# A change to a kernel

A Trainium2 kernel in Tile for eight cores. Each change is traced through the code before it is run; then its result is given, and at the end why.

## The inputs

From the reference program:

~~~python
D_MODEL = 2048
BATCH = 1
SEQ = 256
DEPTH = 1
HEAD_DIM = 128
N_HEADS = D_MODEL // HEAD_DIM
N_HEADS_SB = N_HEADS // 2
N_HEADS_DIL = N_HEADS - N_HEADS_SB
D_SB = N_HEADS_SB * HEAD_DIM
D_DIL = N_HEADS_DIL * HEAD_DIM
QKV_WIDTH = 3 * (D_SB + D_DIL)
DILATED_BRANCHES = ((128, 1), (512, 4), (2048, 16))
QUERY_BLOCK = 128
D_FF = 5504
CONV_WIDTH = 3
ROPE_THETA = 10000.0
RMS_EPS = 1e-6
kernel_name = 'hybrid_stickbreaking_dilated_convffn_layer'
_drawn_inputs = setup_float32
def setup_float32(seed: int = 0) -> dict:
    key = jax.random.key(0)
    ks = jax.random.split(key, 16)
    f32 = jnp.float32
    def gain(k, n):
        return 1.0 + 0.05 * jax.random.normal(k, (DEPTH, n), f32)
    return {
        'x': jax.random.normal(ks[0], (BATCH, SEQ, D_MODEL), f32),
        'pre_mix_gain': gain(ks[1], D_MODEL),
        'post_mix_gain': gain(ks[2], D_MODEL),
        'pre_ffn_gain': gain(ks[3], D_MODEL),
        'post_ffn_gain': gain(ks[4], D_MODEL),
        'w_in': jax.random.normal(ks[5], (DEPTH, D_MODEL, QKV_WIDTH), f32) * D_MODEL ** -0.5,
        'sb_out_gain': gain(ks[6], D_SB),
        'dil_out_gain': gain(ks[7], D_DIL),
        'w_out': jax.random.normal(ks[8], (DEPTH, D_SB + D_DIL, D_MODEL), f32) * (D_SB + D_DIL) ** -0.5,
        'w_up': jax.random.normal(ks[9], (DEPTH, D_MODEL, 2 * D_FF), f32) * D_MODEL ** -0.5,
        'conv_w': jax.random.normal(ks[10], (DEPTH, CONV_WIDTH, 2 * D_FF), f32) * CONV_WIDTH ** -0.5,
        'conv_b': 0.02 * jax.random.normal(ks[11], (DEPTH, 2 * D_FF), f32),
        'w_down': jax.random.normal(ks[12], (DEPTH, D_FF, D_MODEL), f32) * D_FF ** -0.5,
    }
def setup_float32(seed=0):
    import zlib
    import numpy as np
    out = dict(_drawn_inputs(seed))
    spreads = {}
    factors = {'conv_b': 3.435}
    for name, (base, spread) in spreads.items():
        noise = np.random.default_rng([zlib.crc32(name.encode()), seed]).standard_normal(out[name].shape)
        drawn = base * np.exp(spread * noise) if base else spread * noise
        out[name] = __import__('jax').numpy.asarray(drawn.astype(out[name].dtype))
    for name, factor in factors.items():
        out[name] = (out[name] * factor).astype(out[name].dtype)
    return out
def setup_inputs():
    return {k: jnp.asarray(v).astype(jnp.bfloat16) for k, v in setup_float32(0).items()}
~~~

## The kernel

This version passes the check below.

~~~python
import math
import numpy as np
import concourse.bass as bass
from concourse import mybir
BF = mybir.dt.bfloat16
F32 = mybir.dt.float32
I32 = mybir.dt.int32
ACT = mybir.ActivationFunctionType
ALU = mybir.AluOpType
AX = mybir.AxisListType
D = 2048
FF = 5504
FL = FF // 8
EPS = 1e-6
NEG = -1e30
CORES = ("core_a", "core_b", "hbm")
def input_shard_spec():
    return {
        "w_out": (None, None, CORES),
        "w_down": (None, None, CORES),
    }
def _bf16(a):
    import ml_dtypes
    return np.asarray(a, dtype=np.float32).astype(ml_dtypes.bfloat16)
def _constants():
    i = np.arange(128)
    kk, qq = i[:, None], i[None, :]
    def dil_count(d):
        ok = d >= 0
        return (ok & (d <= 128)).astype(int) + (ok & (d % 4 == 0)) + (ok & (d % 16 == 0))
    hi = np.zeros((2, 128, 2, 128), np.float32)
    lo = np.zeros((2, 128, 2, 128), np.float32)
    for b, d in enumerate([qq + 128 - kk, qq - kk]):
        hi[0, :, b] = np.where(d > 0, 0.0, NEG)
        c = dil_count(d)
        lg = np.where(c > 0, np.log(np.maximum(c, 1)), NEG).astype(np.float32)
        h = _bf16(lg).astype(np.float32)
        hi[1, :, b] = h
        lo[1, :, b] = np.where(c > 0, lg - h, 0.0)
    tri = np.where(kk >= qq, -1.0, 0.0)
    ones = np.ones((128, 1), np.float32)
    inv = 10000.0 ** (-np.arange(0, 128, 2, dtype=np.float32) / np.float32(128))
    ang = np.arange(256, dtype=np.float32)[None, :] * inv.astype(np.float32)[:, None]
    cos = np.concatenate([np.cos(ang), np.cos(ang)], 0)
    sin = np.concatenate([np.sin(ang), np.sin(ang)], 0)
    rot = np.zeros((128, 128), np.float32)
    for d in range(64):
        rot[d + 64, d] = -1.0
        rot[d, d + 64] = 1.0
    s = 128.0 ** -0.25
    per = []
    for t in range(2):
        sb, dl = float(t == 0), float(t == 1)
        per.append(np.concatenate([
            (cos if t else np.ones_like(cos)) * s, (sin if t else np.zeros_like(sin)) * s, rot, ones * sb, ones * dl,
            hi[t].reshape(128, 256), lo[t].reshape(128, 256), tri * sb,
        ], 1))
    per = np.stack([per[r // 4] for r in range(8)])
    return _bf16(per), _bf16(np.eye(128))
def kernel(tc, ins, outs):
    nc = tc.nc
    out = outs[0]
    per_np, eye_np = _constants()
    per_d = nc.inline_tensor(per_np, name="per_core_tables")
    eye_d = nc.inline_tensor(eye_np, name="eye_table")
    WP = per_np.shape[2]
    sp, dve, act, pe, pool = nc.sync, nc.vector, nc.scalar, nc.tensor, nc.gpsimd
    from contextlib import ExitStack
    with ExitStack() as st:
        sb = st.enter_context(tc.sbuf_pool(name="sb", bufs=1))
        ps = st.enter_context(tc.psum_pool(name="ps", bufs=1))
        def T(shape, dt, name, tag=None):
            return sb.tile(shape, dt, name=name, **({"tag": tag} if tag else {}))
        def PS(shape, dt, name, bank):
            return ps.tile(shape, dt, name=name, tag=f"bank{bank}")
        HV = range(2)
        og = [T([128, 2, 8, 128], BF, f"og{h}") for h in HV]
        mg = [T([128, 8, 256], BF, f"mg{h}") for h in HV]
        sg1 = [T([8, 128], F32, f"sga{h}") for h in HV]
        sg2 = [T([8, 256], F32, f"sgb{h}") for h in HV]
        yg = [[T([128, 8, 256], BF, f"yg{h}{p}") for p in range(3)] for h in HV]
        fg = [T([128, 8, 256], BF, f"fg{h}") for h in HV]
        tg = [T([128, 8, 2], F32, f"tg{h}") for h in HV]
        xg = [b[:].rearrange("p i r t -> p (i r t)").rearrange("p (r c) -> p r c", r=8) for b in og]
        shared_bufs = og + mg + sg1 + sg2 + yg[0] + yg[1] + fg + tg
        cc = st.enter_context(tc.collective(
            replica_groups=[list(range(8))], shared_outs=[b[:] for b in shared_bufs], sems=len(shared_bufs) + 6))
        sems = iter(cc.sems)
        def gather(dst, mine, rows=False):
            dst = dst[:]
            s = next(sems)
            inc = cc.remote_dma_broadcast_einops(dst, mine, remote_sem=s,
                                                 repeat="R p f -> S (R p) f" if rows else "R p f -> S p R f")
            trigger = cc.last_trigger
            cc.wait_inc(s, inc, acquire=[dst])
            return trigger
        eye = T([128, 128], BF, "eye")
        rowsA = T([40, 128], BF, "rowsA")
        act.dma_start(out=eye[:], in_=eye_d[:, :])
        act.dma_start(out=rowsA[0:16, :], in_=ins["pre_mix_gain"].rearrange("o (k p) -> (o k) p", p=128))
        act.dma_start(out=rowsA[16:32, :], in_=ins["pre_ffn_gain"].rearrange("o (k p) -> (o k) p", p=128))
        act.preload_act_table_set("natural_log_exp_and_others")
        x = ins["x"][0]
        xs = T([128, 2, 2048], BF, "xs", tag="xs")
        for c in range(4):
            sp.dma_start(out=xs[:, :, c * 512:(c + 1) * 512], in_=x.rearrange("(h p) c -> p h c", p=128)[:, :, c * 512:(c + 1) * 512])
        pid = sp.partition_id()
        c256 = pid * 256
        w_in = ins["w_in"][0].rearrange("(k p) c -> p k c", p=128)
        woff = (pid % 4) * 256 + (pid // 4) * 3072
        hoff = (pid % 4) * 256
        win = [T([128, 4, 3, 256], BF, f"win{k}", tag=f"w{k}") for k in range(4)]
        def load_win(kc, g):
            return sp.dma_start(out=win[kc][:, :, g, :], in_=w_in[:, kc * 4:kc * 4 + 4, bass.ds(woff + g * 1024, 256)])
        tab = T([128, WP], BF, "tab")
        per_r = per_d[bass.ds(pid, 1), :, :].rearrange("o p w -> (o p) w")
        for kc in range(4):
            for g in range(2):
                load_win(kc, g)
        sp.dma_start(out=tab[:, 0:642], in_=per_r[:, 0:642])
        load_win(0, 2)
        sp.dma_start(out=tab[:, 642:], in_=per_r[:, 642:])
        bulk = [load_win(kc, 2) for kc in range(1, 4)]
        for row, name, off in ((32, "post_mix_gain", c256), (34, "pre_ffn_gain", c256), (36, "sb_out_gain", hoff), (38, "dil_out_gain", hoff)):
            sp.dma_start(out=rowsA[row:row + 2, :], in_=ins[name][:, bass.ds(off, 256)].rearrange("o (k p) -> (o k) p", p=128))
        xo = T([128, 2, 256], BF, "xo")
        bulk.append(sp.dma_start(out=xo[:], in_=x.rearrange("(h p) c -> p h c", p=128)[:, :, bass.ds(c256, 256)]))
        def sync_after(i, j, why):
            tc.add_manual_dep(i.ins, j.ins.name, mybir.DependencyInfo(mybir.DependencyClass.Sync, mybir.DependencyReason.DATA), reason=why)
        def paced(depth=5, **kw):
            i = sp.dma_start(**kw)
            if len(bulk) >= depth:
                sync_after(i, bulk[-depth], "pace bulk loads")
            bulk.append(i)
            return i
        wo = T([128, 16, 256], BF, "wo", tag="xs")
        w_o = ins["w_out"][0].rearrange("(k p) c -> p k c", p=128)
        for i in range(4):
            paced(out=wo[:, i * 4:i * 4 + 4], in_=w_o[:, i * 4:i * 4 + 4])
        g3b = T([128, 256], BF, "g3b")
        sp.dma_start(out=g3b[:], in_=ins["post_ffn_gain"][:, bass.ds(c256, 256)].to_broadcast([128, 256]))
        rowsB = T([8, FL], BF, "rowsB")
        cw, cb = ins["conv_w"][0], ins["conv_b"]
        fo = pid * FL
        for g in range(2):
            o = fo + g * FF
            sp.dma_start(out=rowsB[g * 4:g * 4 + 3, :], in_=cw[:, bass.ds(o, FL)])
            sp.dma_start(out=rowsB[g * 4 + 3:g * 4 + 4, :], in_=cb[:, bass.ds(o, FL)])
        w_up = ins["w_up"][0].rearrange("(k p) c -> p k c", p=128)
        wuA = [T([128, 8, 752], BF, f"wuA{i}") for i in range(2)]
        wuB = [T([128, 8, 624], BF, f"wuB{i}") for i in range(2)]
        w_up_loads = []
        for grp in (((wuA, 0, 0, 0, 320), (wuB, 0, 1, 0, 256)), ((wuB, 256, 0, 320, 688),), ((wuA, 320, 1, 256, 688),)):
            for i in range(2):
                for dst, o, g, a, b in grp:
                    for k0 in range(0, 8, 2):
                        w_up_loads.append(paced(out=dst[i][:, k0:k0 + 2, o:o + b - a], in_=w_up[:, i * 8 + k0:i * 8 + k0 + 2, bass.ds(fo + g * FF + a, b - a)]))
        wdt = [T([128, 12, 256], BF, f"wd{i}", tag=f"w{i}") for i in range(4)]
        w_dn = ins["w_down"][0].rearrange("(r f) c -> f r c", r=8)
        tiles = [(0, 128), (128, 256), (320, 448), (448, 576), (576, 688), (256, 320)]
        for j in range(6):
            a, b = tiles[j]
            for r in range(0, 8, 4):
                i, e = divmod(j * 8 + r, 12)
                paced(depth=2, out=wdt[i][0:b - a, e:e + 4, :], in_=w_dn[a:b, r:r + 4])
        def wup(k, g, j):
            a, b = tiles[j]
            if j == 5:
                return wuA[k // 8][:, k % 8, 256:384]
            if g == 0:
                return wuA[k // 8][:, k % 8, a:b] if b <= 320 else wuB[k // 8][:, k % 8, a - 64:b - 64]
            return wuB[k // 8][:, k % 8, a:b] if b <= 256 else wuA[k // 8][:, k % 8, a + 64:b + 64]
        cosT, sinT, rotm, flags = tab[:, 0:256], tab[:, 256:512], tab[:, 512:640], tab[:, 640:642]
        m_hi, m_lo, tri = tab[:, 642:898], tab[:, 898:1154], tab[:, 1154:1282]
        E = mybir.EngineType
        st.enter_context(tc.manual_schedule(engines={E.PE, E.DVE, E.Activation, E.Pool}))
        warm = T([128, 512], BF, "warm")
        dve.memset(warm[:], 0.0)
        eyef = T([128, 128], F32, "eyef")
        ones256 = T([128, 256], BF, "ones256")
        pool.memset(ones256[:], 1.0)
        epsc = T([128, 1], F32, "epsc")
        pool.memset(epsc[:], EPS)
        onesm = T([128, 128], BF, "onesm")
        pool.memset(onesm[:], 1.0 / 128.0)
        ones8 = T([8, 128], F32, "ones8")
        pool.memset(ones8[:], 1.0)
        usA = [T([128, 2, 130], F32, f"usA{j}") for j in range(6)]
        for j in range(6):
            pool.memset(usA[j][:, :, 0:2], 0.0)
        ys = [[T([128, 2, 128], BF, f"ys{h}{p}") for p in range(3)] for h in HV]
        for h in HV:
            pool.memset(ys[h][2][:], 0.0)
        pool.tensor_copy(eyef[:], eye[:])
        def keep_warm(n, bank):
            w = PS([128, 512], F32, "wps", bank)
            for _ in range(n):
                pe.matmul(w[:], lhsT=warm[:, 0:128], rhs=warm[:], start=True, stop=True)
        keep_warm(7, 3)
        gA = T([128, 40], F32, "gA")
        hT = T([128, 16, 256], BF, "hT", tag="hT")
        x2T = T([128, 16, 256], BF, "x2T", tag="x2T")
        sxp = T([128, 2, 4], F32, "sxp")
        junk = T([128, 512], BF, "junk")
        qk = [PS([128, 4, 128], F32, f"qk{h}", h) for h in HV]
        ptx = []
        def x2_chunk(q):
            for kk in range(4):
                k = q * 4 + kk
                if q < 2:
                    act.activation(x2T[:, k, :], ptx[q][:, kk, :], ACT.Copy, scale=gA[:, 16 + k:17 + k])
                else:
                    dve.tensor_scalar(out=x2T[:, k, :], in0=ptx[q][:, kk, :], scalar1=gA[:, 16 + k:17 + k], scalar2=None, op0=ALU.mult)
        for q in range(4):
            ptx.append(PS([128, 4, 256], BF, f"ptx{q}", 4 + q))
            for h in HV:
                for kk in range(4):
                    k = q * 4 + kk
                    pe.transpose(ptx[q][:, kk, h * 128:(h + 1) * 128], xs[:, h, k * 128:(k + 1) * 128], eye[:])
            if q == 0:
                pt = PS([128, 32], BF, "ptA", 2)
                pe.transpose(pt[:], rowsA[0:32, :], eye[0:32, 0:32])
                dve.tensor_copy(gA[:, 0:32], pt[:])
            for h in HV:
                act.activation(junk[:], xs[:, h, q * 512:(q + 1) * 512], ACT.Square, accum_out=sxp[:, h, q:q + 1])
            for kk in range(4):
                k = q * 4 + kk
                dve.tensor_scalar(out=hT[:, k, :], in0=ptx[q][:, kk, :], scalar1=gA[:, k:k + 1], scalar2=None, op0=ALU.mult)
        x2_chunk(0)
        def qk_mm(h, ks, gs=(0, 1)):
            for k in ks:
                for n in range(4):
                    i, g = divmod(n, 2)
                    if g not in gs:
                        continue
                    pe.matmul(qk[h][:, n, :], lhsT=win[k // 4][:, k % 4, g, i * 128:(i + 1) * 128], rhs=hT[:, k, h * 128:(h + 1) * 128],
                              start=(k == 0 and n == 0), stop=(k == 15 and n == 3))
        def v_mm(h, ks):
            for k in ks:
                pe.matmul(vp[h][:], lhsT=hT[:, k, h * 128:(h + 1) * 128], rhs=win[k // 4][:, k % 4, 2, :],
                          start=(k == 0), stop=(k == 15))
        sx = T([128, 2], F32, "sx")
        dve.reduce_sum(out=sx[:], in_=sxp[:], axis=AX.X)
        def rsqrt_mean(dst, src, tmp):
            act.activation(tmp, src, ACT.Ln, scale=1.0 / D, bias=epsc[:])
            return act.activation(dst, tmp, ACT.Exp, scale=-0.5)
        sxb = T([128, 256], F32, "sxb")
        r0b = T([128, 256], BF, "r0b")
        cosr = T([128, 256], BF, "cosr")
        sinr = T([128, 256], BF, "sinr")
        f32t = T([128, 256], F32, "f32t")
        keep_warm(3, 3)
        qk_mm(0, range(0, 4))
        qk_mm(1, range(0, 2))
        qk_mm(0, range(4, 8))
        spx = PS([128, 256], F32, "spx", 3)
        for h in HV:
            pe.matmul(spx[:, h * 128:(h + 1) * 128], lhsT=sx[:, h:h + 1].to_broadcast([128, 128]), rhs=eyef[:], start=True, stop=True)
        rsqrt_mean(r0b[:], spx[:], f32t[:])
        r0 = T([128, 2], F32, "r0")
        r0t = T([128, 2], F32, "r0t")
        qk_mm(0, range(8, 12))
        x2_chunk(1)
        x2_chunk(2)
        for g in range(2):
            qk_mm(0, range(12, 16), (g,))
        def each(name, shape, dt, tag=None):
            return [T(shape, dt, f"{name}{h}", tag=tag and f"{tag}{h}") for h in HV]
        q0, t1, t2 = each("q0_", [128, 4, 128], BF, "gl"), each("t1_", [128, 4, 128], BF, "ta"), each("t2_", [128, 4, 128], BF, "tb")
        qr = [T([128, 4, 128], BF, f"qr{h}") for h in HV]
        za, spl, P = ([T([128, 2, 1 + h, 128], dt, f"{n}{h}", tag=f"{n}{h}") for h in HV] for n, dt in (("za", F32), ("spl", BF), ("P", BF)))
        mx, dg, sq = each("mx", [128, 2], F32), each("dgm", [128, 2, 128], BF), each("sq", [128, 2, 2, 128], BF)
        d2, oT, vs = each("d2_", [128, 2, 128], F32), each("oT", [128, 2, 128], BF), each("vs", [128, 256], BF)
        TS = [slice(h * 128, (h + 1) * 128) for h in HV]
        isf = T([128, 2], F32, "isf")
        nall, ndil, dones, sones = (T([128, 128], BF, n) for n in ("nall", "ndil", "dones", "sones"))
        def bc(ap, n, at=1):
            shape = list(ap.shape)
            shape.insert(at, n)
            return ap.unsqueeze(at).to_broadcast(shape)
        def rope_a(h):
            act.activation(q0[h][:], qk[h][:], ACT.Copy)
            dve.tensor_tensor(out=t1[h][:], in0=q0[h][:], in1=bc(cosr[:, TS[h]], 4), op=ALU.mult)
        def rope_b(h, bank):
            rp = PS([128, 4, 128], F32, f"rp{h}", bank)
            pe.matmul(rp[:], lhsT=rotm, rhs=q0[h][:], start=True, stop=True)
            dve.tensor_tensor(out=t2[h][:], in0=rp[:], in1=bc(sinr[:, TS[h]], 4), op=ALU.mult)
            dve.tensor_tensor(out=qr[h][:], in0=t1[h][:], in1=t2[h][:], op=ALU.add)
        def scores(name, h, last, bank):
            t = PS([128, 2, 1 + h, 128], F32, f"{name}{h}", bank)
            a = 0 if h else 128
            for n, m in enumerate((m_hi, m_lo)):
                pe.matmul(t[:].rearrange("p i b q -> p i (b q)"), lhsT=eye[:], rhs=bc(m[:, a:256], 2), start=(n == 0), stop=False)
            for i in HV:
                for b in range(1 + h):
                    pe.matmul(t[:, i, b, :], lhsT=qr[b][:, 2 * i + 1, :], rhs=qr[h][:, 2 * i, :], start=False, stop=(last and i == 1 and b == h))
            return t
        def sp_a(h, z):
            act.activation(za[h][:], z[:], ACT.Abs)
            act.activation(za[h][:], za[h][:], ACT.Exp, scale=-1.0)
            act.activation(za[h][:], za[h][:], ACT.Ln, bias=1.0)
        def sp_b(h, z):
            dve.scalar_tensor_tensor(out=spl[h][:], in0=z[:], scalar=0.0, in1=za[h][:], op0=ALU.max, op1=ALU.add)
        def row_max(h, bank):
            t = PS([128, 2, 128 * (1 + h)], F32, f"zq{h}", bank)
            for b in range(1 + h):
                m = m_hi[:, 0:128] if b < h else m_hi[:, 128:256]
                pe.matmul(t[:, :, b * 128:(b + 1) * 128], lhsT=m, rhs=bc(eye[:], 2), start=(b == 0), stop=False)
            for i in HV:
                for b in range(1 + h):
                    pe.matmul(t[:, i, b * 128:(b + 1) * 128], lhsT=qr[h][:, 2 * i, :], rhs=qr[b][:, 2 * i + 1, :], start=False, stop=(i == 1 and b == h))
            return t
        def max_dg(h, t):
            dve.reduce_max(out=mx[h][:], in_=t[:], axis=AX.X)
            for i in HV:
                dve.tensor_scalar(out=dg[h][:, i, :], in0=eye[:], scalar1=mx[h][:, i:i + 1], scalar2=None, op0=ALU.mult)
        def probs(h, z2):
            pe.matmul(z2[:], lhsT=ndil[:], rhs=bc(dg[h][:], 1 + h, 2), start=False, stop=False)
            if h:
                pe.matmul(z2[:, :, 0, :], lhsT=nall[:], rhs=spl[h][:, :, 1, :], start=False, stop=False)
            pe.matmul(z2[:], lhsT=tri, rhs=spl[h][:], start=False, stop=True)
            act.activation(P[h][:], z2[:], ACT.Exp)
        def heads_a(h, bank, bank2):
            den = PS([128, 2, 128], F32, f"den{h}", bank2)
            pe.matmul(den[:], lhsT=sones[:], rhs=ones256[:], start=True, stop=False)
            for b in range(1 + h):
                pe.matmul(den[:], lhsT=dones[:], rhs=P[h][:, :, b, :], start=False, stop=(b == h))
            act.activation(sq[h][:, 1], den[:], ACT.Square, scale=math.sqrt(EPS))
            n = PS([128, 2, 128], F32, f"nd{h}", bank)
            for i in HV:
                for b in range(1 + h):
                    pe.matmul(n[:, i, :], lhsT=vs[b][:, i * 128:(i + 1) * 128], rhs=P[h][:, i, b, :], start=(b == 0), stop=(b == h))
            act.activation(sq[h][:, 0], n[:], ACT.Square)
            return n
        def heads_b(h, n, bank):
            ss = PS([128, 2, 128], F32, f"ss{h}", bank)
            for a in (1, 0):
                pe.matmul(ss[:], lhsT=onesm[:], rhs=sq[h][:, a], start=(a == 1), stop=(a == 0))
            act.activation(d2[h][:], ss[:], ACT.Ln)
            act.activation(d2[h][:], d2[h][:], ACT.Exp, scale=-0.5)
        def heads_c(h, n):
            for i in HV:
                dve.scalar_tensor_tensor(out=oT[h][:, i, :], in0=n[:, i, :], scalar=hg[:, i:i + 1], in1=d2[h][:, i, :], op0=ALU.mult, op1=ALU.mult)
                gather(og[h][:, i], oT[h][:, i])
        x2_chunk(3)
        dve.tensor_tensor(out=cosr[:], in0=r0b[:], in1=cosT, op=ALU.mult)
        dve.tensor_tensor(out=sinr[:], in0=r0b[:], in1=sinT, op=ALU.mult)
        pool.tensor_copy(isf[:], flags)
        for t, src, col, m in ((nall, ones256, 0, -1.0), (ndil, ones256, 1, -1.0), (dones, ones256, 1, 1.0), (sones, onesm, 0, 1.0)):
            pool.tensor_scalar(out=t[:], in0=src[:, 0:128], scalar1=isf[:, col:col + 1], scalar2=m, op0=ALU.mult, op1=ALU.mult)
        rope_a(0)
        act.activation(sxb[:], spx[:], ACT.Copy)
        rsqrt_mean(r0[:], sx[:], r0t[:])
        qk_mm(1, range(2, 4))
        rope_b(0, 4)
        vp = [PS([128, 256], F32, "vp0", 2)]
        v_mm(0, range(0, 8))
        zA = scores("z", 0, True, 5)
        sp_a(0, zA)
        zqA = row_max(0, 6)
        max_dg(0, zqA)
        sp_b(0, zA)
        yA = scores("y", 0, False, 7)
        v_mm(0, range(8, 16))
        act.activation(vs[0][:], vp[0][:], ACT.Copy, scale=r0[:, 0:1])
        probs(0, yA)
        hg = T([128, 2], F32, "hg")
        gg = T([128, 2], F32, "gg")
        ptb = PS([128, 8], BF, "ptb", 3)
        pe.transpose(ptb[:], rowsA[32:40, :], eye[32:40, 32:40])
        dve.tensor_copy(gA[:, 32:40], ptb[:])
        dve.tensor_scalar(out=hg[:], in0=gA[:, 36:38], scalar1=isf[:, 0:1], scalar2=None, op0=ALU.mult)
        dve.scalar_tensor_tensor(out=hg[:], in0=gA[:, 38:40], scalar=isf[:, 1:2], in1=hg[:], op0=ALU.mult, op1=ALU.add)
        dve.tensor_tensor(out=gg[:], in0=gA[:, 32:34], in1=gA[:, 34:36], op=ALU.mult)
        qk_mm(1, range(4, 5))
        nA = heads_a(0, 0, 6)
        qk_mm(1, range(5, 7))
        heads_b(0, nA, 4)
        heads_c(0, nA)
        qk_mm(1, range(7, 16))
        rope_a(1)
        vp.append(PS([128, 256], F32, "vp1", 3))
        v_mm(1, range(0, 8))
        rope_b(1, 5)
        xoT = T([128, 2, 256], BF, "xoT")
        def own_x(bank):
            pxo = PS([128, 2, 256], BF, "pxo", bank)
            for c in range(2):
                for h in HV:
                    pe.transpose(pxo[:, c, TS[h]], xo[:, h, c * 128:(c + 1) * 128], eye[:])
            act.activation(xoT[:], pxo[:], ACT.Copy)
        ms, sqm, mraw, m1 = (each(n, [128, 2, 128], BF) for n in ("ms", "sqm", "mraw", "m1"))
        prod = each("prod", [128, 2, 2, 128], BF)
        st1, st2r = each("st1", [1, 128], F32), each("st2r", [1, 256], F32)
        def out_proj(h, banks):
            mp = [PS([128, 128], F32, f"mp{h}{c}", banks[c]) for c in range(2)]
            for i in range(2):
                for c in range(2):
                    for r in range(8):
                        pe.matmul(mp[c][:], lhsT=wo[:, 2 * r + i, c * 128:(c + 1) * 128], rhs=og[h][:, i, r, :],
                                  start=(i == 0 and r == 0), stop=(i == 1 and r == 7))
            for c in range(2):
                act.activation(sqm[h][:, c], mp[c][:], ACT.Square)
                dve.tensor_scalar(out=ms[h][:, c], in0=mp[c][:], scalar1=gg[:, c:c + 1], scalar2=None, op0=ALU.mult)
            return mp
        def mix_send(h, mp, bank):
            s1 = PS([1, 128], F32, f"s1_{h}", bank)
            for c in range(2):
                pe.matmul(s1[:], lhsT=ones256[:, 0:1], rhs=sqm[h][:, c], start=(c == 0), stop=(c == 1))
            act.activation(st1[h][:], s1[:], ACT.Copy)
            gather(sg1[h], st1[h][:], rows=True)
            for c in range(2):
                act.activation(mraw[h][:, c], mp[c][:], ACT.Copy)
            return gather(mg[h], ms[h][:].rearrange("p c t -> p (c t)"))
        def cross_a0(h):
            for c in range(2):
                dve.tensor_scalar(out=m1[h][:, c], in0=mraw[h][:, c], scalar1=gA[:, 32 + c:33 + c], scalar2=None, op0=ALU.mult)
        def cross_a(h):
            dve.tensor_tensor(out=prod[h][:, :, 0], in0=m1[h][:], in1=xoT[:, :, TS[h]], op=ALU.mult)
            dve.tensor_tensor(out=prod[h][:, :, 1], in0=m1[h][:], in1=m1[h][:], op=ALU.mult)
        def cross_b(h, bank):
            s2 = PS([1, 256], F32, f"s2_{h}", bank)
            for c in range(2):
                pe.matmul(s2[:], lhsT=ones256[:, 0:1], rhs=prod[h][:, c], start=(c == 0), stop=(c == 1))
            dve.tensor_copy(st2r[h][:], s2[:])
            gather(sg2[h], st2r[h][:], rows=True)
        r1w = each("r1w", [128, 128], BF)
        r1f, tq, r2s = (each(n, [128, 128], F32) for n in ("r1f", "tq", "r2s"))
        r1t, r2t = (each(n, [128, 128], F32, "rt") for n in ("r1t", "r2t"))
        x1T = T([128, 2, 16, 128], BF, "x1T", tag="hT")
        def mix_norm(h, bank):
            p = PS([128, 128], F32, f"sm{h}", bank)
            pe.matmul(p[:], lhsT=ones8[:], rhs=sg1[h][:], start=True, stop=True)
            rsqrt_mean(r1w[h][:], p[:], r1t[h][:])
            act.activation(r1f[h][:], r1t[h][:], ACT.Exp, scale=-0.5)
        def x1_chunk(h, q):
            a, b = ((0, 2), (2, 6), (6, 10), (10, 16))[q]
            dst = x1T[:, h, a:b, :]
            dve.tensor_tensor(out=dst, in0=mg[h][:, a // 2:b // 2].rearrange("p r (c t) -> p (r c) t", c=2), in1=bc(r1w[h][:], b - a), op=ALU.mult)
            dve.tensor_tensor(out=dst, in0=dst, in1=x2T[:, a:b, TS[h]], op=ALU.add)
        def x1_norm(h, bank):
            p = PS([128, 2, 128], F32, f"sn{h}", bank)
            pe.matmul(p[:], lhsT=ones8[:], rhs=sg2[h][:], start=True, stop=True)
            t = tq[h][:]
            dve.tensor_tensor(out=t, in0=r1f[h][:], in1=p[:, 1], op=ALU.mult)
            dve.scalar_tensor_tensor(out=t, in0=p[:, 0], scalar=2.0, in1=t, op0=ALU.mult, op1=ALU.add)
            dve.tensor_tensor(out=t, in0=t, in1=r1f[h][:], op=ALU.mult)
            dve.tensor_tensor(out=t, in0=t, in1=sxb[:, TS[h]], op=ALU.add)
            return rsqrt_mean(r2s[h][:], t, r2t[h][:])
        x1o = T([128, 2, 256], BF, "x1o")
        def residual_a(h):
            pool.tensor_tensor(out=m1[h][:], in0=m1[h][:], in1=bc(r1w[h][:], 2), op=ALU.mult)
        def residual_b(bank):
            mn = PS([128, 2, 256], F32, "mn", bank)
            pe.matmul(mn[:], lhsT=eye[:], rhs=xo[:], start=True, stop=False)
            for h in HV:
                for c in range(2):
                    pe.matmul(mn[:, h, TS[c]], lhsT=m1[h][:, c], rhs=eye[:], start=False, stop=(h == 1 and c == 1))
            act.activation(x1o[:], mn[:], ACT.Copy)
            for h in HV:
                gather(xg[h], x1o[:, h])
        gB = T([128, 48], F32, "gB")
        def conv_params(bank):
            ptc = PS([128, 7, 8], BF, "ptc", bank)
            for j, (a, b) in enumerate(tiles[:5] + [(256, 384), (192, 320)]):
                pe.transpose(ptc[0:b - a, j, :], rowsB[:, a:b], eye[0:8, 0:8])
            return ptc
        def conv_params_copy(ptc):
            dve.tensor_copy(gB[:, 0:32], ptc[:, 0:4, :].rearrange("p j s -> p (j s)"))
            dve.tensor_copy(gB[0:112, 32:40], ptc[0:112, 4, :])
            dve.tensor_copy(gB[0:64, 40:44], ptc[0:64, 5, 0:4])
            dve.tensor_copy(gB[64:128, 40:44], ptc[64:128, 6, 4:8])
        class Tile:
            def __init__(self, j, h, bank, acc):
                self.j, self.h, self.bank, self.tag = j, h, bank, acc
                self.n = tiles[j][1] - tiles[j][0] if j < 5 else 128
                self.G = 1 if j == 5 else 2
                self.u = None
            def mm(self, ks=range(16), gs=(0, 1)):
                if self.u is None:
                    self.u = PS([128, 2, 128], F32, f"u{self.j}{self.h}", self.bank)
                    self.first = True
                for k in ks:
                    for g in gs[:self.G]:
                        pe.matmul(self.u[0:self.n, g, :], lhsT=wup(k, g, self.j), rhs=x1T[:, self.h, k, :],
                                  start=self.first, stop=(k == 15 and g == self.G - 1))
                        self.first = False
            def conv_a(self):
                n, G, j, h = self.n, self.G, self.j, self.h
                self.us = us = usA[j] if h == 0 else T([128, 2, 130], F32, f"usB{j}", tag=("za1", "spl1")[j % 2])
                if h:
                    pool.tensor_copy(us[0:n, 0:G, 0:2], usA[j][0:n, 0:G, 128:130])
                dve.tensor_tensor(out=us[0:n, 0:G, 2:130], in0=self.u[0:n, 0:G, :], in1=bc(r2s[h][0:n, :], G), op=ALU.mult)
                self.acc = T([128, 2, 128], F32, f"acc{j}{h}", tag=self.tag)
                for g in range(G):
                    col = j * 8 + g * 4
                    act.activation(self.acc[0:n, g], us[0:n, g, 2:130], ACT.Identity, scale=gB[0:n, col + 2:col + 3], bias=gB[0:n, col + 3:col + 4])
            def tap(self, g, tap):
                n, col = self.n, self.j * 8 + g * 4 + tap
                dve.scalar_tensor_tensor(out=self.acc[0:n, g], in0=self.us[0:n, g, tap:tap + 128], scalar=gB[0:n, col:col + 1], in1=self.acc[0:n, g], op0=ALU.mult, op1=ALU.add)
            def conv_b(self, split=False):
                n = self.n
                split = split and self.G == 2
                if split:
                    t = T([128, 128], F32, f"tap{self.j}{self.h}", tag=("za0", "P1")[self.j % 2])
                    col = self.j * 8 + 4
                    act.activation(t[0:n], self.us[0:n, 1, 0:128], ACT.Copy, scale=gB[0:n, col:col + 1])
                for g in range(self.G):
                    self.tap(g, 1)
                    if g == 0 or not split:
                        self.tap(g, 0)
                if split:
                    pool.tensor_tensor(out=self.acc[0:n, 1], in0=self.acc[0:n, 1], in1=t[0:n], op=ALU.add)
            def gelu(self):
                self.gl = T([128, 128], F32, f"gel{self.j}{self.h}", tag=f"gl{self.j % 2}")
                if self.j < 5:
                    return act.activation(self.gl[0:self.n], self.acc[0:self.n, 0], ACT.Gelu_apprx_tanh)
                return act.activation(self.gl[64:128], self.acc[0:64, 0], ACT.Gelu_apprx_tanh)
            def send(self):
                j, n, y = self.j, self.n, ys[self.h][self.j // 2]
                if j < 5:
                    pool.tensor_tensor(out=y[0:n, j % 2], in0=self.gl[0:n], in1=self.acc[0:n, 1], op=ALU.mult)
                else:
                    pool.tensor_tensor(out=y[0:64, 1], in0=self.gl[64:128], in1=self.acc[64:128, 0], op=ALU.mult)
                if j % 2:
                    gather(yg[self.h][j // 2], y[:].rearrange("p a t -> p (a t)"))
        def down(h, f, cols, j):
            n = tiles[j][1] - tiles[j][0]
            for r in range(8):
                pe.matmul(f, lhsT=yg[h][j // 2][0:n, r, TS[j % 2]], rhs=wdt[(j * 8 + r) // 12][0:n, (j * 8 + r) % 12, cols],
                          start=(j == 0 and r == 0), stop=(j == 5 and r == 7))
        mp = out_proj(0, (0, 2))
        mgA = mix_send(0, mp, 6)
        sync_after(w_up_loads[11], mgA, "keep the queue short for the mix exchange")
        v_mm(1, range(8, 16))
        zB = scores("z", 1, True, 7)
        act.activation(vs[1][:], vp[1][:], ACT.Copy, scale=r0[:, 1:2])
        cross_a0(0)
        mix_norm(0, 3)
        sp_a(1, zB)
        zqB = row_max(1, 4)
        own_x(5)
        yB = scores("y", 1, False, 6)
        x1_chunk(0, 0)
        max_dg(1, zqB)
        keep_warm(2, 0)
        x1_chunk(0, 1)
        sp_b(1, zB)
        TAGS = ("ta0", "tb0", "ta1", "tb1")
        A = [Tile(j, 0, (0, 2, 4, 5, 6, 0)[j], TAGS[(0, 1, 2, 3, 0, 1)[j]]) for j in range(6)]
        B = [Tile(j, 1, (1, 3, 2, 4, 5, 6)[j], TAGS[(2, 3, 0, 1, 2, 3)[j]]) for j in range(6)]
        for q, ks in enumerate((range(0, 2), range(2, 6), range(6, 10), range(10, 16))):
            A[0].mm(ks)
            A[1].mm(ks)
            if q == 0:
                x1_chunk(0, 2)
            if q == 1:
                probs(1, yB)
                x1_chunk(0, 3)
                cross_a(0)
                cross_b(0, 5)
            if q == 2:
                nB = heads_a(1, 1, 7)
        heads_b(1, nB, 3)
        heads_c(1, nB)
        A[2].mm(range(0, 8), gs=(0,))
        x1_norm(0, 7)
        A[2].mm(range(8, 16), gs=(0,))
        ptc = conv_params(5)
        conv_params_copy(ptc)
        A[0].conv_a()
        A[1].conv_a()
        A[3].mm(gs=(0,))
        A[0].conv_b()
        A[1].conv_b()
        mp = out_proj(1, (1, 3))
        A[4].mm(range(8), gs=(0,))
        mix_send(1, mp, 7)
        cross_a0(1)
        cross_a(1)
        A[4].mm(range(8, 16), gs=(0,))
        cross_b(1, 7)
        A[2].mm(gs=(1,))
        mix_norm(1, 7)
        A[2].conv_a()
        A[3].mm(range(8), gs=(1,))
        x1_chunk(1, 0)
        x1_chunk(1, 1)
        A[3].mm(range(8, 16), gs=(1,))
        last = x1_norm(1, 7)
        with tc.issue_after(last.ins):
            act.preload_act_table_set("gelu_apprx_tanh_and_others")
        x1_chunk(1, 2)
        x1_chunk(1, 3)
        for t in A[0:2]:
            t.gelu()
            t.send()
        for h in HV:
            residual_a(h)
        A[3].conv_a()
        A[2].conv_b()
        seq = A[2:] + B
        for n, t in enumerate(seq):
            if n + 1 < len(seq) and n:
                nx = seq[n + 1]
                nx.mm(gs=(1,) if nx is A[4] else (0, 1))
                nx.conv_a()
            if t is not A[2]:
                t.conv_b(True)
            last = t.gelu()
            if n:
                seq[n - 1].send()
            if n == 4:
                residual_b(7)
        with tc.issue_after(last.ins):
            act.preload_act_table_set("natural_log_exp_and_others")
        seq[-1].send()
        st2 = [T([128, 2], F32, f"st2{h}") for h in HV]
        for h in HV:
            dve.memset(st2[h][:], 0.0)
        fs = [T([128, 256], BF, f"fs{h}") for h in HV]
        s2 = T([128, 2], F32, "s2")
        r3 = T([128, 2], F32, "r3")
        r3t = T([128, 2], F32, "r3t")
        fin = T([128, 2, 2048], BF, "fin", tag="hT")
        sc = T([128, 2, 512], BF, "sc", tag="x2T")
        pieces = [[slice(0, 256)], TS]
        for h in HV:
            for a, cols in enumerate(pieces[h]):
                w = cols.stop - cols.start
                f = PS([128, w], F32, f"fp{h}{a}", 1 + h + a)
                for j in range(6):
                    down(h, f[:], cols, j)
                act.activation(junk[:, 0:w], f[:], ACT.Square, accum_out=st2[h][:, a:a + 1])
                if a == len(pieces[h]) - 1:
                    gather(tg[h], st2[h][:])
                dve.tensor_tensor(out=fs[h][:, cols], in0=f[:], in1=g3b[:, cols], op=ALU.mult)
                gather(fg[h][:, :, cols], fs[h][:, cols])
            dve.reduce_sum(out=s2[:, h:h + 1], in_=tg[h][:].rearrange("p r s -> p (r s)"), axis=AX.X)
            rsqrt_mean(r3[:, h:h + 1], s2[:, h:h + 1], r3t[:, h:h + 1])
            def cut(c):
                return [t.rearrange("p r c -> p (r c)")[:, c * 512:(c + 1) * 512] for t in (
                    fin[:, h].rearrange("p (r c) -> p r c", c=256), xg[h], fg[h][:])]
            def store(c):
                sp.dma_start(out=out[0, h * 128:(h + 1) * 128, c * 512:(c + 1) * 512], in_=fin[:, h, c * 512:(c + 1) * 512])
            for n, c in enumerate((1, 3)):
                o, x1, f = cut(c)
                act.activation(sc[:, n], f, ACT.Copy, scale=r3[:, h:h + 1])
                o0, x10, f0 = cut(c - 1)
                dve.scalar_tensor_tensor(out=o0, in0=f0, scalar=r3[:, h:h + 1], in1=x10, op0=ALU.mult, op1=ALU.add)
                store(c - 1)
                dve.tensor_tensor(out=o, in0=sc[:, n], in1=x1, op=ALU.add)
                store(c)
~~~

## The check

Each version is built for the chip and then run in the instruction-level simulator with its race detector on. The run must end, and the outputs must be finite and agree with the reference within bounds. A version can fail by a data race, a semaphore race, a deadlock, NaN or inf, wrong values, a read of memory that it has not written, or a refusal by the build. The simulator fills memory that was never written with NaN and refuses most reads of bytes that still belong to an earlier tile. Tile gives a tile its slot at its first write; tiles of one tag take their slots in the order in which the code first writes them, while other ready work may be reordered; a deadlock over slots is found when the kernel is built.

## Change 1, to the kernel above

~~~diff
--- before.py
+++ after.py
@@ -204,10 +204,10 @@
         junk = T([128, 512], BF, "junk")
         qk = [PS([128, 4, 128], F32, f"qk{h}", h) for h in HV]
         ptx = []
-        def x2_chunk(q):
-            for kk in range(4):
+        def x2_chunk(q, kks=range(4)):
+            for kk in kks:
                 k = q * 4 + kk
-                if q < 2:
+                if q in (0, 3):
                     act.activation(x2T[:, k, :], ptx[q][:, kk, :], ACT.Copy, scale=gA[:, 16 + k:17 + k])
                 else:
                     dve.tensor_scalar(out=x2T[:, k, :], in0=ptx[q][:, kk, :], scalar1=gA[:, 16 + k:17 + k], scalar2=None, op0=ALU.mult)
@@ -342,7 +342,6 @@
             for i in HV:
                 dve.scalar_tensor_tensor(out=oT[h][:, i, :], in0=n[:, i, :], scalar=hg[:, i:i + 1], in1=d2[h][:, i, :], op0=ALU.mult, op1=ALU.mult)
                 gather(og[h][:, i], oT[h][:, i])
-        x2_chunk(3)
         dve.tensor_tensor(out=cosr[:], in0=r0b[:], in1=cosT, op=ALU.mult)
         dve.tensor_tensor(out=sinr[:], in0=r0b[:], in1=sinT, op=ALU.mult)
         pool.tensor_copy(isf[:], flags)
@@ -351,6 +350,7 @@
         rope_a(0)
         act.activation(sxb[:], spx[:], ACT.Copy)
         rsqrt_mean(r0[:], sx[:], r0t[:])
+        x2_chunk(3, range(2))
         qk_mm(1, range(2, 4))
         rope_b(0, 4)
         vp = [PS([128, 256], F32, "vp0", 2)]
@@ -360,10 +360,11 @@
         zqA = row_max(0, 6)
         max_dg(0, zqA)
         sp_b(0, zA)
-        yA = scores("y", 0, False, 7)
+        yA = scores("y", 0, False, 3)
         v_mm(0, range(8, 16))
         act.activation(vs[0][:], vp[0][:], ACT.Copy, scale=r0[:, 0:1])
         probs(0, yA)
+        x2_chunk(3, range(2, 4))
         hg = T([128, 2], F32, "hg")
         gg = T([128, 2], F32, "gg")
         ptb = PS([128, 8], BF, "ptb", 3)
@@ -380,7 +381,7 @@
         qk_mm(1, range(7, 16))
         rope_a(1)
         vp.append(PS([128, 256], F32, "vp1", 3))
-        v_mm(1, range(0, 8))
+        v_mm(1, range(0, 2))
         rope_b(1, 5)
         xoT = T([128, 2, 256], BF, "xoT")
         def own_x(bank):
@@ -400,7 +401,9 @@
                         pe.matmul(mp[c][:], lhsT=wo[:, 2 * r + i, c * 128:(c + 1) * 128], rhs=og[h][:, i, r, :],
                                   start=(i == 0 and r == 0), stop=(i == 1 and r == 7))
             for c in range(2):
-                act.activation(sqm[h][:, c], mp[c][:], ACT.Square)
+                last = act.activation(sqm[h][:, c], mp[c][:], ACT.Square)
+                if h == 0 and c == 1:
+                    sync_after(w_up_loads[11], last, "keep the queue short for the mix exchange")
                 dve.tensor_scalar(out=ms[h][:, c], in0=mp[c][:], scalar1=gg[:, c:c + 1], scalar2=None, op0=ALU.mult)
             return mp
         def mix_send(h, mp, bank):
@@ -530,12 +533,13 @@
                 pe.matmul(f, lhsT=yg[h][j // 2][0:n, r, TS[j % 2]], rhs=wdt[(j * 8 + r) // 12][0:n, (j * 8 + r) % 12, cols],
                           start=(j == 0 and r == 0), stop=(j == 5 and r == 7))
         mp = out_proj(0, (0, 2))
-        mgA = mix_send(0, mp, 6)
-        sync_after(w_up_loads[11], mgA, "keep the queue short for the mix exchange")
-        v_mm(1, range(8, 16))
+        mix_send(0, mp, 6)
+        v_mm(1, range(2, 16))
+        ptc = conv_params(5)
         zB = scores("z", 1, True, 7)
         act.activation(vs[1][:], vp[1][:], ACT.Copy, scale=r0[:, 1:2])
         cross_a0(0)
+        conv_params_copy(ptc)
         mix_norm(0, 3)
         sp_a(1, zB)
         zqB = row_max(1, 4)
@@ -549,7 +553,7 @@
         TAGS = ("ta0", "tb0", "ta1", "tb1")
         A = [Tile(j, 0, (0, 2, 4, 5, 6, 0)[j], TAGS[(0, 1, 2, 3, 0, 1)[j]]) for j in range(6)]
         B = [Tile(j, 1, (1, 3, 2, 4, 5, 6)[j], TAGS[(2, 3, 0, 1, 2, 3)[j]]) for j in range(6)]
-        for q, ks in enumerate((range(0, 2), range(2, 6), range(6, 10), range(10, 16))):
+        for q, ks in enumerate((range(0, 2), range(2, 6), range(6, 10), range(10, 13), range(13, 16))):
             A[0].mm(ks)
             A[1].mm(ks)
             if q == 0:
@@ -558,32 +562,30 @@
                 probs(1, yB)
                 x1_chunk(0, 3)
                 cross_a(0)
-                cross_b(0, 5)
             if q == 2:
                 nB = heads_a(1, 1, 7)
-        heads_b(1, nB, 3)
-        heads_c(1, nB)
-        A[2].mm(range(0, 8), gs=(0,))
+                cross_b(0, 5)
+            if q == 3:
+                heads_b(1, nB, 3)
+                heads_c(1, nB)
+        A[2].mm(gs=(0,))
         x1_norm(0, 7)
-        A[2].mm(range(8, 16), gs=(0,))
-        ptc = conv_params(5)
-        conv_params_copy(ptc)
         A[0].conv_a()
         A[1].conv_a()
         A[3].mm(gs=(0,))
         A[0].conv_b()
         A[1].conv_b()
+        A[4].mm(gs=(0,))
         mp = out_proj(1, (1, 3))
-        A[4].mm(range(8), gs=(0,))
+        A[2].mm(range(8), gs=(1,))
         mix_send(1, mp, 7)
         cross_a0(1)
         cross_a(1)
-        A[4].mm(range(8, 16), gs=(0,))
+        A[2].mm(range(8, 16), gs=(1,))
         cross_b(1, 7)
-        A[2].mm(gs=(1,))
+        A[3].mm(range(8), gs=(1,))
         mix_norm(1, 7)
         A[2].conv_a()
-        A[3].mm(range(8), gs=(1,))
         x1_chunk(1, 0)
         x1_chunk(1, 1)
         A[3].mm(range(8, 16), gs=(1,))
@@ -638,16 +640,20 @@
                 gather(fg[h][:, :, cols], fs[h][:, cols])
             dve.reduce_sum(out=s2[:, h:h + 1], in_=tg[h][:].rearrange("p r s -> p (r s)"), axis=AX.X)
             rsqrt_mean(r3[:, h:h + 1], s2[:, h:h + 1], r3t[:, h:h + 1])
-            def cut(c):
-                return [t.rearrange("p r c -> p (r c)")[:, c * 512:(c + 1) * 512] for t in (
+            def piece(a, b):
+                return [t.rearrange("p r c -> p (r c)")[:, a:b] for t in (
                     fin[:, h].rearrange("p (r c) -> p r c", c=256), xg[h], fg[h][:])]
-            def store(c):
-                sp.dma_start(out=out[0, h * 128:(h + 1) * 128, c * 512:(c + 1) * 512], in_=fin[:, h, c * 512:(c + 1) * 512])
-            for n, c in enumerate((1, 3)):
-                o, x1, f = cut(c)
+            def fused(a, b):
+                o, x1, f = piece(a, b)
+                dve.scalar_tensor_tensor(out=o, in0=f, scalar=r3[:, h:h + 1], in1=x1, op0=ALU.mult, op1=ALU.add)
+                sp.dma_start(out=out[0, h * 128:(h + 1) * 128, a:b], in_=o)
+            def split(n, a, b):
+                o, x1, f = piece(a, b)
                 act.activation(sc[:, n], f, ACT.Copy, scale=r3[:, h:h + 1])
-                o0, x10, f0 = cut(c - 1)
-                dve.scalar_tensor_tensor(out=o0, in0=f0, scalar=r3[:, h:h + 1], in1=x10, op0=ALU.mult, op1=ALU.add)
-                store(c - 1)
                 dve.tensor_tensor(out=o, in0=sc[:, n], in1=x1, op=ALU.add)
-                store(c)
+                sp.dma_start(out=out[0, h * 128:(h + 1) * 128, a:b], in_=o)
+            fused(0, 256)
+            fused(256, 512)
+            split(0, 512, 1024)
+            fused(1024, 1536)
+            split(1, 1536, 2048)
~~~

### Trace

1. Hunks in order.
 - `x2_chunk` gains `kks`; chunks 0 and 3 run on ACT, 1 and 2 on DVE (`ptx` banks 4 to 7, tile `x2T`).
 - The single `x2_chunk(3)` goes. Two columns are done after `rsqrt_mean(r0...)`, two after `probs(0, yA)`.
 - `yA` moves from bank 7 to bank 3.
 - `v_mm(1, ...)` splits 0..2 / 2..16 (bank 3, `win`, `hT`).
 - The hold on `w_up_loads[11]` now names the last `Square` of `out_proj(0)`.
 - `ptc` (bank 5) and `conv_params_copy` move up before `zB` and `mix_norm(0, 3)`.
 - The A[0]/A[1] loop has five trips; `cross_b(0, 5)`, `heads_b/c(1)` move into it.
 - `A[2]`, `A[3]`, `A[4]` matmuls are regrouped around `out_proj(1)`.
 - The final store is cut into five pieces through `piece`, `fused`, `split`.

2. Bank 7 at the start. `ptx[3]` is written by eight transposes and read by DVE into `hT`, then by ACT twice. Is anything put in bank 7 before the second ACT read? The next bank 7 tile is now `zB = scores("z", 1, True, 7)`, first written after `out_proj(0)`. Its PE write must wait for `x2_chunk(3, range(2, 4))`, ACT instructions placed far earlier, reading only `ptx[3]` and `gA`. No cycle arises.

3. Bank 3 sequence: `wps`, `spx`, `yA`, `ptb`, `vp1`, `sm0`, `ss1`, `mp11`, `u11`, then `fp11`. The readers of `spx` are the `Ln` of `rsqrt_mean(r0b...)` and `act.activation(sxb[:], spx[:], ACT.Copy)`. That copy precedes `scores("y", 0, False, 3)` in the text, and on ACT it stands directly behind `rope_a(0)`, whose input `qk[0]` is complete. Then `ptb` waits for the `Exp` in `probs(0, yA)`. That `Exp` waits for PE matmuls that precede the `ptb` transpose. `yA` is [128, 2, 1, 128] fp32, 1 KiB, so it fits a bank. Its first matmul has `start=(n == 0)`; the group closes at the `tri` matmul with no other bank 3 matmul between, so no zero region is cleared under it. The only matmuls interleaved are `v_mm(0, 8..16)` in bank 2.

4. `x2T` coverage. Chunk 0 gives k 0..3, chunks 1 and 2 give 4..11, chunk 3 gives 12, 13 and then 14, 15. The first reader of k 10..15 is `x1_chunk(0, 3)`, much later on DVE. All sixteen are written under that name. Both engines may read PSUM, and the ACT `Copy` with a `scale` column is the form chunk 0 uses. ACT and DVE sharing a `ptx` bank is a collision candidate; accesses to one PSUM tensor by two engines are serialized by bank, so it closes.

5. `v_mm(1)`. k=0,1 run with `start` at k=0; then come `rope_b(1, 5)` in bank 5, `out_proj(0, (0, 2))` in banks 0 and 2, `mix_send` in bank 6; then k=2..15, with `stop` at 15. Does any of them touch bank 3? None does, so the bits that k=0 set survive; the Trainium skill's PSUM page puts the cleared region at one 2 KiB bank and the written quadrants. `vp0` in bank 2 was read by `vs[0]` before `mp01`. `hT` lives until k=15, and `x1T` of the same tag is first written at `x1_chunk(0, 0)`, later in the text; that DVE write waits on PE matmuls that do not wait on it. The `win` slots are likewise released later for `wdt`; those loads stand behind `w_up` on SP, and `v_mm(1)` needs nothing from them.

6. The hold. `sync_after(w_up_loads[11], last, ...)` fires for h=0, c=1. `last` is a local of `out_proj`, and an activation result carries `.ins`, as `last.ins` further down shows. Can the `Square` need a load queued behind number 11? It needs `mp01`, hence `wo` (issued before `w_up`), `og[0]` from all cores, and hence `win`, `tab`, `rowsA`, all earlier. Group one has 2·2·4 = 16 loads, so index 11 exists. `rowsB` also precedes. No cycle; the hold ends sooner than before, and loads of `wuA/wuB` share no bytes with the exchange.

7. Bank 5: `ptx1`, `zA`, `rp1`, `ptc`, `pxo`, `s2_0`, `u30`, `u41`. `rp1` is read by DVE in `rope_b(1)` before the `ptc` transposes are due. `ptc` is read in `conv_params_copy(ptc)`, on DVE behind `cross_a0(0)`, which needs `mraw[0]`, whose ACT copies stand in `mix_send(0)`. Then `own_x(5)` on PE waits for that DVE copy. Could DVE be waiting on a PE instruction after `own_x`? Before it DVE has only `ms`, `m1` and `gB`, all fed by earlier PE work. `pxo` is read by ACT into `xoT`, which `cross_a(0)` needs before `s2_0` is formed. The A[3] tile follows the DVE read `st2r`. `rowsB` has all eight rows loaded, and the columns of `gB` written are those written before.

8. Loop by hand. q=0: k 0,1, then `x1_chunk(0, 2)` gives 6..9. q=1: k 2..5, `probs(1)`, chunk 3 gives 10..15, `cross_a(0)`. q=2: k 6..9, `heads_a(1, 1, 7)`, `cross_b(0, 5)`. q=3: k 10..12, `heads_b(1, nB, 3)`, `heads_c`. q=4: k 13..15, `stop` at 15. Every `x1T` column is written before use. Bank 7 goes `zB`, `den1`, `sn0`: `zB` has its last reader in `sp_b(1, zB)`, `den1` in an ACT `Square`. Bank 1 goes `qk1`, `nd1`, `mp10`; `nd1` is read last by `heads_c(1)`, ahead of `out_proj(1, (1, 3))`.

9. Gathers take semaphores in call order: og[0] twice, sg1[0], mg[0], sg2[0], og[1] twice, and so on. `cross_b(0)` still comes before `heads_c(1)`, so the sequence is unchanged and every core runs the same one. `x1_norm(0, 7)` waits for sg2[0] from all cores, and each sends it at q=2 without needing anything later.

10. Regrouped tiles. A[2] bank 4: g=0 all k with `start` on its first, then g=1 0..7 and 8..15 without; its g=1 columns have clear bits, so they overwrite then add. A[3] bank 5 and A[4] bank 6 are the same; A[3] g=1 is 0..7, then 8..15; A[4] g=1 comes in `seq`. `yB` (bank 6) was consumed in `probs(1)` before A[4]. Around them bank 7 goes `sn0`, `s1_1`, `s2_1`, `sm1`, `sn1`, each read by an ACT or DVE instruction placed before the next write. A[2] `conv_a` follows its last g=1 matmul; `r2s[0]` is ready.

11. The end. Pieces 0..256, 256..512, 512..1024, 1024..1536, 1536..2048 cover 2048 columns once. `sc[:, n]` is 512 wide and both splits are 512. `o` is the same contiguous view of `fin` the arithmetic writes, so the store is ordered after it. `fin` takes the `hT` slot after the last `x1T` matmul. The closures use `h` only within its trip.

12. Weighing. The riskiest new access is the late ACT read of `ptx[3]` after `yA` left bank 7, together with `yA` entering bank 3 after `spx`. The lines that close it are `zB = scores("z", 1, True, 7)` as the next user of bank 7, and the `sxb` copy preceding `yA`. The early `ptc` closes by DVE order. No fault was met, so the forecast is that the version passes.

Verdict before the run: it passes the check (chance of passing: 88 in 100).

### Result

The version passed the check.

## Why change 1 passed

A near version deadlocked:

~~~text
concourse.bass_interp.DeadlockException: Deadlock detected!
Tile y0_519 (needed by I-520, InstMatmult from kernel.py::293) is waiting for a slot of tag 'bank7' of pool 'ps' (bufs=1); all of that tag's slots are held by ptx3_320.
If the tiles on a line above must be live at the same time, raise bufs= for their tag or give some of them another tag.
Core 0, ins I-186, InstDMACopy from kernel.py::131 deadlocked waiting for instruction I-688, InstActivation from kernel.py::404 to complete in instruction I-186
Core 0, ins I-187, InstDMACopy from kernel.py::131 deadlocked waiting for instruction I-186, InstDMACopy from kernel.py::131 to start in instruction I-187
[cut]
~~~

From that version to this one:

~~~diff
--- before.py
+++ after.py
@@ -361,5 +361,5 @@
         max_dg(0, zqA)
         sp_b(0, zA)
-        yA = scores("y", 0, False, 7)
+        yA = scores("y", 0, False, 3)
         v_mm(0, range(8, 16))
         act.activation(vs[0][:], vp[0][:], ACT.Copy, scale=r0[:, 0:1])
~~~

The place most easily broken is bank 7. Change 1 leaves `ptx[3]` alive there, because `x2_chunk(3, range(2, 4))` now stands after `probs(0, yA)`. With `yA = scores("y", 0, False, 7)`, as in the near version, a cycle closes. The first matmul of `yA` needs the one slot of `bank7`; that slot is freed only by the last ACT read of `ptx[3]`; under `manual_schedule` that read stands on ACT behind the `Exp` of `probs(0, yA)`; and that `Exp` reads `yA`.

The message names the first link: tile `y0_519`, needed by matmul I-520, waits for `bank7`, held by `ptx3_320`. The remaining links follow from the code's order. The waits of I-186 and I-187 printed below it are likely consequences, since nothing past the stuck matmul runs.

The deciding line is `yA = scores("y", 0, False, 3)`. Bank 3's earlier tile is `spx`, whose last read, `act.activation(sxb[:], spx[:], ACT.Copy)`, is on ACT before `probs(0, yA)`. Bank 7 is next taken by `zB`, written after both halves of chunk 3. In the kernel before the change, `x2_chunk(3)` ran on DVE well before `yA`, so bank 7 was free in time.

The rule, one slot per tag with `bufs=1`, comes from the code and the message.

On a chip. No chip run of this version is shown, and a pass in the simulator leaves that open.

The trace in hindsight. The forecast was right. Steps 2 and 3 decided it: bank 7's next tile is `zB`, and `yA` in bank 3 follows the `sxb` copy. Step 12 names the same pair, though no step spells out the cycle that bank 7 would have made.

Step 1 is false where it says that `cross_b(0, 5)` moves into the A[0]/A[1] loop: it already stood there at q=1 and moves to q=2, and only `heads_b` and `heads_c` come in from outside. Step 8 places it rightly.

Step 7 is too narrow at "Before it DVE has only `ms`, `m1` and `gB`": that holds only from `out_proj(0)` on. Earlier on DVE stand also `max_dg(0)`, `heads_c(0)` and rope work; all are fed by earlier PE work, so the conclusion stands.

Step 10's "each read by an ACT or DVE instruction placed before the next write" holds on recount: `sn0`, `s1_1`, `s2_1`, `sm1`, `sn1`. The pass settles the doubts over slots and the early `ptc`.

To carry over. When a read of a PSUM tile is moved later in a manually scheduled kernel with one slot per bank, check that the bank's next tile is not needed by an instruction standing ahead of that read on the same engine.
